# A change to a kernel

A Trainium2 kernel in raw Bass. Each change is traced through the code before it is run; then its result is given, and at the end why.

## The inputs

From the reference program:

~~~python
D_MODEL = 1024
BATCH = 1
SEQ = 512
DEPTH = 2
N_CONV_LAYERS = DEPTH // 2
N_ATTN_LAYERS = DEPTH - N_CONV_LAYERS
CONV_WIDTH = 31
WINDOW_DILATIONS = ((128, 1), (512, 4), (2048, 16))
N_GROUPS = len(WINDOW_DILATIONS)
HEADS_PER_GROUP = 8
HEAD_DIM = 128
GROUP_WIDTH = HEADS_PER_GROUP * HEAD_DIM
Q_WIDTH = N_GROUPS * GROUP_WIDTH
ATTN_OUT_WIDTH = HEADS_PER_GROUP * HEAD_DIM
ATTN_BLOCK = 128
ROPE_THETA = 500000.0
ROT_DIM = HEAD_DIM // 4
NEG_INF = -1e30
N_EXPERTS = 64
TOP_K = 8
EXPERT_DIM = 256
SHARED_DIM = 256
ROUTED_SCALE = 2.5
MOE_ROWS = 128
DEEPNORM_ALPHA = (2.0 * DEPTH) ** 0.25
DEEPNORM_BETA = (8.0 * DEPTH) ** -0.25
LN_EPS = 1e-5
kernel_name = "yoco_conformer_dilated_attn_moe"
_drawn_inputs = setup_inputs
def setup_inputs(seed: int = 0) -> dict:
    key = jax.random.key(seed)
    ks = iter(jax.random.split(key, 32))
    f32 = jnp.float32
    def nrm(shape, scale):
        return jax.random.normal(next(ks), shape, f32) * scale
    D = D_MODEL
    nA, nB = N_CONV_LAYERS, N_ATTN_LAYERS
    return {
        "x": nrm((BATCH, SEQ, D), 1.0),
        "positions": jnp.broadcast_to(jnp.arange(SEQ, dtype=jnp.int32), (BATCH, SEQ)),
        "ln1_g": 1.0 + nrm((DEPTH, D), 0.02),
        "ln1_b": nrm((DEPTH, D), 0.02),
        "ln2_g": 1.0 + nrm((DEPTH, D), 0.02),
        "ln2_b": nrm((DEPTH, D), 0.02),
        "conv_w_in": nrm((nA, D, 2 * D), D ** -0.5),
        "conv_b_in": nrm((nA, 2 * D), 0.02),
        "conv_w_dw": nrm((nA, CONV_WIDTH, D), CONV_WIDTH ** -0.5),
        "conv_b_dw": nrm((nA, D), 0.02),
        "conv_ln_g": 1.0 + nrm((nA, D), 0.02),
        "conv_ln_b": nrm((nA, D), 0.02),
        "conv_w_out": nrm((nA, D, D), D ** -0.5 * DEEPNORM_BETA),
        "conv_b_out": nrm((nA, D), 0.02),
        "w_kv": nrm((D, 2 * Q_WIDTH), D ** -0.5),
        "attn_w_q": nrm((nB, D, Q_WIDTH), D ** -0.5),
        "attn_w_o": nrm((nB, ATTN_OUT_WIDTH, D), ATTN_OUT_WIDTH ** -0.5 * DEEPNORM_BETA),
        "router_w": nrm((DEPTH, D, N_EXPERTS), D ** -0.5),
        "router_bias": nrm((DEPTH, N_EXPERTS), 0.01),
        "exp_w_gate": nrm((DEPTH, N_EXPERTS, D, EXPERT_DIM), D ** -0.5),
        "exp_w_up": nrm((DEPTH, N_EXPERTS, D, EXPERT_DIM), D ** -0.5),
        "exp_w_down": nrm((DEPTH, N_EXPERTS, EXPERT_DIM, D), EXPERT_DIM ** -0.5 * DEEPNORM_BETA),
        "sh_w_gate": nrm((DEPTH, D, SHARED_DIM), D ** -0.5),
        "sh_w_up": nrm((DEPTH, D, SHARED_DIM), D ** -0.5),
        "sh_w_down": nrm((DEPTH, SHARED_DIM, D), SHARED_DIM ** -0.5 * DEEPNORM_BETA),
    }
def setup_inputs(seed=0):
    import zlib
    import numpy as np
    out = dict(_drawn_inputs(seed))
    spreads = {}
    factors = {'conv_ln_b': 2.699, 'conv_b_in': 2.946, 'conv_ln_g': 2.91}
    for name, (base, spread) in spreads.items():
        noise = np.random.default_rng([zlib.crc32(name.encode()), seed]).standard_normal(out[name].shape)
        drawn = base * np.exp(spread * noise) if base else spread * noise
        out[name] = __import__('jax').numpy.asarray(drawn.astype(out[name].dtype))
    for name, factor in factors.items():
        out[name] = (out[name] * factor).astype(out[name].dtype)
    return out
~~~

## The kernel

This version passes the check below. Parts that the changes do not touch are left out, as marked.

~~~python
from contextlib import ExitStack
import numpy as np
import concourse.bass as bass
from concourse import mybir
# ... lines 5 to 10 stand in the diff
P = 128
D = 1024
KT = D // P
T = 512
NT = T // P
TAPS = 31
HEADS = 8
QW = 3 * D
E = 64
F = 256
TOPK = 8
OVER = 32
NB = E + OVER
CH = 2048
# ... lines 25 to 33 left out
def build(nc, x, positions, ln1_g, ln1_b, ln2_g, ln2_b, conv_w_in, conv_b_in, conv_w_dw, conv_b_dw,
          conv_ln_g, conv_ln_b, conv_w_out, conv_b_out, w_kv, attn_w_q, attn_w_o, router_w, router_bias,
          exp_w_gate, exp_w_up, exp_w_down, sh_w_gate, sh_w_up, sh_w_down, inv_freq, out):
    xrows = nc.dram_tensor("xrows", [T, D], F32, kind="Internal").ap()
    acc = nc.dram_tensor("acc", [T + P, D], F32, kind="Internal").ap()
    etab = nc.dram_tensor("etab", [2, NB], I32, kind="Internal").ap()
    stat_ex = nc.dram_tensor("stat_ex", [2, T, 2 * HEADS], F32, kind="Internal").ap()
    ctx = ExitStack()
    with ctx:
        def sb(name, shape, dt=F32):
# ... lines 44 to 53 stand in the diff
        inv_d = sb("inv_d", [P, P])
        iota_f = sb("iota_f", [P, P])
        mask_near = sb("mask_near", [P, 256])
        mask_first = sb("mask_first", [P, 256])
        mask_far = sb("mask_far", [P, 256])
        imod = sb("imod", [P, P], I32)
        RW = sb("RW", [P, 2, KT, E])
        RB = sb("RB", [P, 2, E])
        LNG = sb("LNG", [P, D])
        LNB = sb("LNB", [P, D])
        cosT = sb("cosT", [32, T])
        sinT = sb("sinT", [32, T])
# ... lines 66 to 68 left out
        IDX = sb("IDX", [P, NB], U32)
        GTAB = sb("GTAB", [P, NB])
        IDXG = sb("IDXG", [P, 2], U32)
        IDXS = sb("IDXS", [P, 2], U32)
        base1 = sb("base1", [P, E])
        over_c = sb("over_c", [P, E])
        erow = sb("erow", [1, NB], I32)
# ... lines 76 to 84 left out
        extra = sb("extra", [1, 1], I32)
        etmp = sb("etmp", [32, 2], I32)
# ... lines 87 to 89 left out
        s8i = sb("s8i", [P, NT * 8], I32)
        b8i = sb("b8i", [P, NT * 8], I32)
        p8i = sb("p8i", [P, NT * 8], I32)
# ... lines 93 to 96 left out
        cnt = sb("cnt", [E, 4])
        cntB = sb("cntB", [E, P])
        obs = sb("obs", [P, E + 1])
        tabf = sb("tabf", [P, NB])
        delta = sb("delta", [P, E])
        statN = sb("statN", [P, 2, NT, 2 * HEADS])
        statP = sb("statP", [P, 2, NT, 2 * HEADS])
# ... lines 104 to 109 stand in the diff
            if len(shape) == 2:
                return ap.rearrange("p (a b) -> p a b", a=shape[0])
            if len(shape) == 3:
                return ap.rearrange("p (a b c) -> p a b c", a=shape[0], b=shape[1])
            return ap
        HALO = TAPS - 1
        HP = big(0, KT, HALO + T)
        Y = big(4352, KT, T)
        SG = big(8448, 2, T)
        SQ = big(9472, 2, T)
        RS = big(10496, T)
        DWR = BIG[0:TAPS, 11008:11008 + D]
        ROT = BIG[0:32, 16384:16384 + 4 * T].rearrange("p (a b) -> p a b", a=4)
        POSI = BIG[0:32, 18432:18432 + T]
        BOUT = big(15360, D)
        V = BIG[:, 0:12288].rearrange("p (g n c) -> p g n c", g=3, n=NT)
        O0 = big(12288, NT, D)
        XTP = big(12288, KT, T)
        O12 = big(0, NT, D)
        QT = big(16384, 2, 2, T)
        KTT = big(18432, 2, 2, T)
        PR = big(20480, NT, 256)
        PRT = big(21504, 8, P)
        RT = BIG[0:32, 22528:22528 + 2 * T].rearrange("p (a b) -> p a b", a=2)
        OT = big(4096, HEADS, T)
        SC, BI, BR, MK, GS, GT, SLM = (big(256 * i, NT, E) for i in range(7))
        EQ = BIG[:, 2048:4096].rearrange("p (n j e) -> p n j e", n=NT, j=8)
        EG = BIG[:, 4096:6144].rearrange("p (n j e) -> p n j e", n=NT, j=8)
        PJ = big(6144, 4, P)
        RR = big(6656, 4, 2 * NB)
        SLs = big(7424, 2, F)
        UPs = big(7936, 2, F)
        HSs = big(8448, 2, F)
        HTs = big(8960, 2, F)
# ... lines 144 to 150 stand in the diff
        HTm = big(20736, 2, F)
        s_vec, s_posd, s_zero, s_etab0 = sem("vec_loaded"), sem("pos_loaded"), sem("zeros_stored"), sem("etab_head")
        s_xin = [sem(f"x_loaded{n}") for n in range(NT)]
# ... lines 154 to 164 left out
        s_mu, s_yc, s_sq, s_vm = sem("mean_ready"), sem("centred"), sem("squared"), sem("variance_steps")
        s_std, s_t, s_z = sem("conv_std"), sem("conv_normed"), sem("conv_silu")
        s_mix = [sem(f"mix{i}_product") for i in range(2)]
# ... lines 168 to 179 stand in the diff
        s_et = [sem(f"etab_stored{i}") for i in range(2)]
        s_sgu = [sem(f"shared_gate_up{i}") for i in range(2)]
        s_ssl = [sem(f"shared_silu{i}") for i in range(2)]
# ... lines 183 to 187 left out
        s_ax = [sem(f"acc_tile{i}") for i in range(2)]
        s_acc = [[sem(f"acc_stored{i}_{k}") for k in range(2)] for i in range(2)]
        s_xg0 = [sem(f"gather_cleared{i}") for i in range(2)]
# ... lines 191 to 197 stand in the diff
        s_ht = [sem(f"hidden_transposed{i}") for i in range(2)]
        s_he = [sem(f"hidden_T_copied{i}") for i in range(2)]
# ... lines 200 to 202 left out
        s_scat = [sem(f"scattered{i}") for i in range(2)]
# ... lines 204 to 211 left out
        s_ic = [sem(f"indices_copied{i}") for i in range(2)]
        s_go = [sem(f"indirect_dmas_released{i}") for i in range(2)]
# ... lines 214 to 219 left out
        def wide(src, c):
            return src[:, c * F:(c + 1) * F].rearrange("(k p) n -> p k n", p=P)
# ... lines 222 to 268 left out
        def _(sp):
            def load_chunk(i):
# ... lines 271 to 273 left out
                sp.dma_start(W[:, slot, :].rearrange("p (k n) -> p k n", k=k), src).then_inc(s_w[slot], 16)
            def ln_vectors(r):
# ... lines 276 to 278 left out
                sp.dma_start(LNG[:, :], g[r // 2:r // 2 + 1, :].broadcast_to([P, D])).then_inc(s_gb, 16)
                sp.dma_start(LNB[:, :], b[r // 2:r // 2 + 1, :].broadcast_to([P, D])).then_inc(s_gb, 16)
            def store_xrows(l):
                for n in range(NT):
                    sp.wait_ge(s_norm, 2 * NT * l + n + 1)
                    sp.dma_start(xrows[n * P:(n + 1) * P, :], X[:, n, :]).then_inc(s_xr[l], 16)
            def moe(l):
                freed = freed_first if l == 0 else freed_last
                def load(slot, e):
                    s, c = slot // 3, slot % 3
                    if c < 2:
                        src = (exp_w_gate, exp_w_up)[c][l, bass.ds(e, 1)].rearrange("e (k p) n -> p (e k) n", p=P)
                        dst = W[:, slot, :].rearrange("p (k n) -> p k n", k=KT)
                    else:
                        src = exp_w_down[l, bass.ds(e, 1)].rearrange("e (k p) n -> p (e k) n", p=P)
                        dst = W[:, slot, :].rearrange("p (k n) -> p k n", k=2)
                    sp.dma_start(dst, src).then_inc(s_mw[l][slot], 16)
                for slot in (3, 4, 5, 0, 1, 2):
                    sp.wait_ge(*freed[slot])
                    load(slot, slot // 3)
                for n in range(NT):
                    sp.wait_ge(s_ax[l], n + 1)
                    sp.dma_start(acc[n * P:(n + 1) * P, :], AXB[:, n % 2, :]).then_inc(s_acc[l][n % 2], 16)
                sp.wait_ge(s_tab[l], 2)
                sp.dma_start(etab[l, E:NB].rearrange("(a b) -> a b", b=1), etmp[:, 1:2]).then_inc(s_et[l], 16)
                sp.wait_ge(s_et[l], 16)
# ... lines 305 to 313 stand in the diff
                    load(3 * s + 2, e)
                load_gate_up(2, 0)
                with sp.Fori(0, n - 2) as it:
                    load_gate_up(it * 2 + 3, 1)
                    load_down(it * 2 + 2, 0)
                    load_gate_up(it * 2 + 4, 0)
                    load_down(it * 2 + 3, 1)
# ... lines 321 to 323 left out
                for t in range(NT):
                    if t == 0:
                        sp.wait_ge(s_scat[l], n * 32)
                    sp.dma_start(X[:, t, :], acc[t * P:(t + 1) * P, :]).then_inc(s_back[l], 16)
                return n
            for row, (v, k) in enumerate(((conv_b_in, 16), (conv_b_dw, 8), (conv_ln_g, 8), (conv_ln_b, 8))):
# ... lines 330 to 332 left out
            for n in range(NT):
                sp.dma_start(X[:, n, :], x[0, n * P:(n + 1) * P, :]).then_inc(s_xin[n], 16)
            load_chunk(0)
            load_chunk(1)
            sp.dma_start(POSI.bitcast(I32), positions.broadcast_to([32, T])).then_inc(s_posd, 16)
# ... lines 338 to 340 left out
            sp.dma_start(BOUT, conv_b_out.broadcast_to([P, D])).then_inc(s_gb, 16)
# ... lines 342 to 346 left out
            sp.dma_start(acc[T:T + P, :], XG[:, 0, :]).then_inc(s_zero, 16)
# ... lines 348 to 372 left out
            for n in range(NT):
                sp.wait_ge(s_norm, 3 * NT + n + 1)
                sp.dma_start(out[0, n * P:(n + 1) * P, :], X[:, n, :]).then_inc(s_out, 16)
# ... lines 376 to 378 left out
        def _(pool):
# ... lines 380 to 401 left out
            pool.affine_select(out=ident[:, :], in_=ident[:, :], compare_op=ALU.not_equal, fill=1.0, base=0,
                               pattern=[[-1, P]], channel_multiplier=1)
            pool.affine_select(out=before[:, :], in_=ones[:, :], compare_op=ALU.is_gt, fill=0.0, base=0,
# ... lines 405 to 421 left out
            def moe(l):
                pool.wait_ge(s_norm, 2 * NT * l + NT)
                pool.wait_ge(s_zero, 16)
                link(pool.memset(XG[:, 0:2, :], 0.0))
                for n in range(NT):
# ... lines 427 to 429 left out
                    pool.tensor_tensor(HSs[:, n % 2, :], SLs[:, n % 2, :], UPs[:, n % 2, :], ALU.mult).then_inc(s_sh[l], 1)
                    if n >= 1:
                        mix_in(l, n - 1)
                mix_in(l, NT - 1)
                pool.wait_ge(s_tab[l], 2)
# ... lines 435 to 446 stand in the diff
                    pool.wait_ge(s_yv[l], b + 1)
# ... lines 448 to 470 stand in the diff
                link(pool.tensor_scalar(AXB[:, n % 2, :], X[:, n, :], ALPHA, None, ALU.mult))
                pool.wait_ge(s_sye[l], 2 * n + 2)
                pool.tensor_tensor(AXB[:, n % 2, :], AXB[:, n % 2, :], YS[:, n % 2, :], ALU.add).then_inc(s_ax[l], 1)
# ... lines 474 to 476 left out
            for k in range(KT):
                pool.tensor_copy(XTP[:, k, :].rearrange("p (j i) -> p j i", j=NT),
                                 XT[:, k, :].rearrange("p (i j) -> p j i", j=NT)).then_inc(s_xtp, 1)
            moe(1)
        @block.scalar
        def _(act):
            A = nc.scalar.activation
            def xt_low(q):
                n = q % NT
                act.wait_ge(s_xps, q + 1)
                A(XT[:, 0:4, n * P:(n + 1) * P], PS[:, 4 + 2 * (n % 2), :].rearrange("p (k t) -> p k t", k=4),
                  ACT.Copy).then_inc(s_xta, 1)
            def norm_round(r):
                for n in range(NT):
                    act.wait_ge(s_nvar, NT * r + n + 1)
                    A(std1[:, :], mv[:, 1:2], ACT.Sqrt, bias=eps[:, :]).then_inc(s_nstd, 1)
                    if r < 3:
                        if n >= 1:
                            xt_low(NT * (r + 1) + n - 1)
                if r < 3:
# ... lines 497 to 504 stand in the diff
                        if n >= 2:
                            act.wait_ge(s_sh[l], n - 1)
                        A(SLs[:, n % 2, :], PS[:, 4 + n % 2, 0:F], ACT.Silu).then_inc(s_ssl[l], 1)
                        A(UPs[:, n % 2, :], PS[:, 4 + n % 2, F:2 * F], ACT.Copy).then_inc(s_ssl[l], 1)
                    if n >= 1:
# ... lines 510 to 513 left out
                        A(HTs[:, m % 2, :], PS[:, 6, 0:F], ACT.Copy).then_inc(s_she[l], 1)
                        for h in range(2):
                            act.wait_ge(s_sy[l], 2 * m + h + 1)
                            if m >= 2 and h == 0:
                                act.wait_ge(s_ax[l], m - 1)
# ... lines 519 to 527 stand in the diff
                def out_low(b, s):
                    act.wait_ge(s_yd[l], b + 1)
# ... lines 530 to 552 stand in the diff
            for n in range(NT):
                xt_low(n)
            act.wait_ge(s_vev, 2)
            for j in range(KT):
# ... lines 557 to 559 left out
                A(SG[:, j % 2, :], PS[:, 2 + j % 2, :], ACT.Sigmoid, bias=vecT[:, 8 + j:9 + j]).then_inc(s_sg, 1)
            act.wait_ge(s_ang, 3)
            A(sinT[:, :], ROT[:, 0, :], ACT.Sin).then_inc(s_trig, 1)
            A(cosT[:, :], ROT[:, 1, :], ACT.Sin).then_inc(s_trig, 1)
            for j in range(KT):
# ... lines 565 to 567 left out
                A(SQ[:, j % 2, :], Y[:, j, :], ACT.Square).then_inc(s_sq, 1)
            act.wait_ge(s_vm, KT)
            A(RS, PS[:, 5, :], ACT.Sqrt, bias=eps[:, :]).then_inc(s_std, 1)
            for j in range(KT):
                act.wait_ge(s_t, j + 1)
                A(Y[:, j, :], Y[:, j, :], ACT.Silu, scale=vecT[:, 24 + j:25 + j], bias=vecT[:, 32 + j:33 + j]).then_inc(s_z, 1)
# ... lines 574 to 576 left out
            for c in range(3 * 2 * NT):
                if c % 2 == 0:
                    act.wait_ge(s_v, c + 1)
                    g, hf, n = c // 8, (c // 4) % 2, c % 4
                    A(V[:, g, n, hf * 512:(hf + 1) * 512], PS[:, c % 4, :], ACT.Copy).then_inc(s_ve, 1)
            def qk_copy(i, g, par, item):
                for w, dst in enumerate((QT, KTT)):
                    act.wait_ge(s_qk, 2 * i + w + 1)
                    o = dst[:, par, item, :]
                    if g == 0:
                        A(o, PS[:, w, :], ACT.Copy).then_inc(s_qke, 1)
                    else:
                        A(o.rearrange("p (j i) -> p j i", j=NT), PS[:, w, :].rearrange("p (i j) -> p j i", j=NT),
                          ACT.Copy).then_inc(s_qke, 1)
# ... lines 591 to 599 left out
            def probs_T(u):
                act.wait_ge(s_pt, u + 1)
                A(PRT[:, 0:4, :], PS[:, 4, :].rearrange("p (k t) -> p k t", k=4), ACT.Copy).then_inc(s_pte, 1)
                A(PRT[:, 4:8, :], PS[:, 5, :].rearrange("p (k t) -> p k t", k=4), ACT.Copy).then_inc(s_pte, 1)
# ... lines 604 to 616 left out
            for d in range(2):
                act.wait_ge(s_dve_w, 2 * d + 2)
                for k in range(2):
                    A(wt[:, d, k, :, :], wt[:, d, k, :, :], ACT.Exp).then_inc(s_wexp, 1)
# ... lines 621 to 624 left out
        def _(dve):
# ... lines 626 to 631 left out
            def xt_high(q):
                n = q % NT
                dve.wait_ge(s_xps, q + 1)
                v.tensor_copy(XT[:, 4:8, n * P:(n + 1) * P],
                              PS[:, 5 + 2 * (n % 2), :].rearrange("p (k t) -> p k t", k=4)).then_inc(s_xtv, 1)
            def norm_round(r):
                dve.wait_ge(s_gb, 16 + 32 * (r + 1))
                for n in range(NT):
                    if r % 2 == 0:
# ... lines 641 to 643 left out
                        link(v.scalar_tensor_tensor(X[:, n, :].rearrange("p (a b) -> p a b", a=2),
                                                    X[:, n, :].rearrange("p (a b) -> p a b", a=2), ALPHA,
                                                    PS[:, b:b + 2, :], ALU.mult, ALU.add))
                        if l == 0:
                            link(v.tensor_tensor(X[:, n, :], X[:, n, :], BOUT, ALU.add))
                    elif n == 0:
                        dve.wait_ge(s_back[r // 2], 16 * NT)
                    for h in range(2):
                        last = v.bn_stats(bns[:, h, :], X[:, n, h * 512:(h + 1) * 512])
# ... lines 653 to 656 left out
                    link(v.tensor_scalar(X[:, n, :], X[:, n, :], mv[:, 0:1], rstd1[:, :], ALU.subtract, ALU.mult))
                    link(v.tensor_tensor(X[:, n, :], X[:, n, :], LNG[:, :], ALU.mult))
                    v.tensor_tensor(X[:, n, :], X[:, n, :], LNB[:, :], ALU.add).then_inc(s_norm, 1)
                    if r < 3 and n >= 1:
                        xt_high(NT * (r + 1) + n - 1)
                if r < 3:
                    xt_high(NT * (r + 1) + NT - 1)
# ... lines 664 to 670 stand in the diff
                    last = v.max(m8[:, n, :], BI[:, n, :])
                link(last)
# ... lines 673 to 680 stand in the diff
                link(v.tensor_scalar(grec[:, :], grec[:, :], ROUTED_SCALE, None, ALU.mult))
                link(v.tensor_tensor(GT, GS, grec[:, :].unsqueeze(2).broadcast_to([P, NT, E]), ALU.mult))
                dve.wait_ge(s_pos[l], 2)
                for k in range(3):
                    last = v.tensor_scalar(cnt[:, k:k + 1], PS[0:E, 2, 0:1], float(P * (k + 1)), None, ALU.is_gt)
# ... lines 686 to 693 stand in the diff
                link(v.scalar_tensor_tensor(SLM, pos, float(P), delta[:, :].unsqueeze(1).broadcast_to([P, NT, E]),
                                            ALU.is_ge, ALU.mult))
                link(v.tensor_tensor(SLM, SLM, pos, ALU.add))
                link(v.tensor_tensor(SLM, SLM, base1[:, :].unsqueeze(1).broadcast_to([P, NT, E]), ALU.add))
                link(v.tensor_tensor(SLM, SLM, MK, ALU.mult))
# ... lines 699 to 705 left out
                for n in range(NT):
                    last = v.tensor_tensor(EG[:, n], EQ[:, n], GT[:, n:n + 1, :].broadcast_to([P, 8, E]), ALU.mult)
                link(last)
                link(v.tensor_reduce(g8[:, :, :], EG, AXX, ALU.add))
                s8f = s8[:, :, :].rearrange("p n j -> p (n j)")
                link(v.tensor_scalar(s8i[:, :], s8f, -1.0, None, ALU.add))
# ... lines 712 to 715 left out
                for i in range(NT * 8):
# ... lines 717 to 719 left out
                    v.tensor_scalar(RR[:, i % 4, 0:NB], iota_f[:, 0:NB], b8[:, i:i + 1], pcol[:, 2 + i // 8:3 + i // 8],
                                    ALU.is_equal, ALU.mult)
                    v.tensor_scalar(RR[:, i % 4, NB:2 * NB], iota_f[:, 0:NB], b8[:, i:i + 1],
                                    g8[:, i // 8, i % 8:i % 8 + 1], ALU.is_equal, ALU.mult).then_inc(s_pj[l], 1)
                v.tensor_scalar(tabf[0:32, 0:E], obs[0:32, 1:E + 1], pcol[0:32, 0:1], 0.0,
                                ALU.is_le, ALU.add, accum_out=small[0:32, 0:1])
                link(v.tensor_scalar(small[0:1, 1:2], obs[0:1, E:E + 1], 1.0, None, ALU.add))
                link(v.tensor_scalar(small[0:1, 2:3], small[0:1, 1:2], 0.0, None, ALU.add))
                link(v.tensor_scalar(etmp[:, 1:2], small[0:32, 0:1], float(E - 1), None, ALU.min))
                link(v.tensor_scalar(etmp[0:1, 0:1], small[0:1, 2:3], 0.0, None, ALU.add))
                v.tensor_scalar(extra[0:1, 0:1], etmp[0:1, 0:1], 1, None, ALU.logical_shift_right).then_inc(s_tab[l], 1)
                dve.wait_ge(s_tb[l], NT * 8)
                link(v.tensor_scalar(tabf[:, :], PS[:, 0, 256:256 + NB], 0.0, pcol[:, 1:2],
                                     ALU.is_equal, ALU.mult))
                link(v.tensor_tensor(tabf[:, :], tabf[:, :], PS[:, 0, 256:256 + NB], ALU.add))
                link(v.tensor_copy(GTAB[:, :], PS[:, 0, 256 + NB:256 + 2 * NB]))
                v.tensor_scalar(IDX[:, :], tabf[:, :], -1.0, None, ALU.add).then_inc(s_tab[l], 1)
            def moe(l):
# ... lines 738 to 743 stand in the diff
                        dve.wait_ge(s_ht[l], b - 1)
                    v.scalar_tensor_tensor(Hm[:, s, :], SLm[:, s, :], GTAB[:, bass.ds(b, 1)], PS[:, 3 + s, F:2 * F],
                                           ALU.mult, ALU.mult).then_inc(s_hd[l], 1)
                def hidden_T(b, s):
                    dve.wait_ge(s_ht[l], b + 1)
                    v.tensor_copy(HTm[:, s, :], PS[:, 2, 0:F]).then_inc(s_he[l], 1)
                def out_high(b, s):
                    dve.wait_ge(s_yd[l], b + 1)
                    if not (isinstance(b, int) and b < 2):
                        dve.wait_ge(s_scat[l], (b - 1) * 16)
# ... lines 754 to 764 stand in the diff
                    step(it * 2, 0, True)
                    step(it * 2 + 1, 1, True)
                step(n * 2 - 2, 0, False)
                step(n * 2 - 1, 1, False)
# ... lines 769 to 772 left out
            v.tensor_scalar(mask_far[:, P:256], imod[:, :], 0.0, NEG, ALU.not_equal, ALU.mult).then_inc(s_ang, 1)
            dve.wait_ge(s_posd, 32)
            link(v.tensor_copy(ROT[:, 2, :], POSI.bitcast(I32)))
            link(v.tensor_scalar(ROT[:, 2, :], ROT[:, 2, :], invf[:, :], None, ALU.mult))
            link(v.tensor_scalar(ROT[:, 3, :], ROT[:, 2, :], float(1.0 / (2.0 * np.pi)), None, ALU.mult))
            link(v.tensor_scalar(ROT[:, 3, :], ROT[:, 3, :], MAGIC, None, ALU.add))
            link(v.tensor_scalar(ROT[:, 3, :], ROT[:, 3, :], MAGIC, None, ALU.subtract))
            for c in TWO_PI:
                link(v.scalar_tensor_tensor(ROT[:, 2, :], ROT[:, 3, :], -c, ROT[:, 2, :], ALU.mult, ALU.add))
            v.tensor_scalar(ROT[:, 0, :], ROT[:, 2, :], -PI_LO, PI_LO, ALU.max, ALU.min).then_inc(s_ang, 1)
            link(v.tensor_scalar(ROT[:, 1, :], ROT[:, 2, :], float(np.pi / 2), None, ALU.add))
            link(v.tensor_scalar(ROT[:, 3, :], ROT[:, 1, :], float(np.pi), float(-2.0 * np.pi), ALU.is_gt, ALU.mult))
            link(v.tensor_tensor(ROT[:, 1, :], ROT[:, 1, :], ROT[:, 3, :], ALU.add))
# ... lines 786 to 788 left out
            for j in range(KT):
                dve.wait_ge(s_sg, j + 1)
                v.scalar_tensor_tensor(HP[:, j, HALO:], PS[:, j % 2, :], vecT[:, j:j + 1], SG[:, j % 2, :],
                                       ALU.add, ALU.mult).then_inc(s_h, 1)
                dve.wait_ge(s_h, j + 1)
                link(v.tensor_scalar(Y[:, j, :], HP[:, j, 0:T], dwT[:, j, 0:1], vecT[:, 16 + j:17 + j], ALU.mult, ALU.add))
                for w in range(1, TAPS):
                    ins = v.scalar_tensor_tensor(Y[:, j, :], HP[:, j, w:w + T], dwT[:, j, w:w + 1], Y[:, j, :],
# ... lines 797 to 802 left out
            for j in range(KT):
                v.tensor_tensor(Y[:, j, :], Y[:, j, :], PS[:, 4, :], ALU.subtract).then_inc(s_yc, 1)
            dve.wait_ge(s_std, 1)
            link(v.reciprocal(RS, RS))
            for j in range(KT):
                dve.wait_ge(s_sq, KT)
                v.tensor_tensor(Y[:, j, :], Y[:, j, :], RS, ALU.mult).then_inc(s_t, 1)
# ... lines 810 to 819 left out
            def rotate(i, g, par, item):
                swap = list(range(16, 32)) + list(range(16))
                for w, dst in enumerate((QT, KTT)):
# ... lines 823 to 839 left out
                    v.tensor_tensor(src, RT[:, 0, :], RT[:, 1, :], ALU.add).then_inc(s_rot, 1)
            def row_max(u):
# ... lines 842 to 852 left out
                v.tensor_scalar(st[:, :, h], mx[:, :], -QSCALE, None, ALU.mult).then_inc(s_m, 1)
# ... lines 854 to 870 left out
            for d, st in enumerate((statN, statP)):
                link(v.tensor_tensor(wt[:, d, 2], st[:, 0, :, 0:HEADS], st[:, 1, :, 0:HEADS], ALU.min))
                for k in range(2):
                    v.tensor_tensor(wt[:, d, k], wt[:, d, 2], st[:, k, :, 0:HEADS], ALU.subtract).then_inc(s_dve_w, 1)
# ... lines 875 to 882 left out
            for d, o in enumerate((O0, O12)):
                for n in range(NT):
                    on = o[:, n, :].rearrange("p (h c) -> p h c", h=HEADS)
                    v.tensor_tensor(on, on, wt[:, d, 3, n, :].unsqueeze(2).broadcast_to([P, HEADS, P]),
                                    ALU.mult).then_inc(s_wts, 1)
            for c in range(2 * NT):
                d, n = c // NT, c % NT
                for hf in range(2):
# ... lines 891 to 894 left out
                    else:
# ... lines 896 to 898 left out
                        v.tensor_tensor(dst, dst, src, ALU.add).then_inc(s_ote, 1)
# ... lines 900 to 903 left out
        def _(pe):
            mm = nc.tensor.matmul
            def x_T(q):
# ... lines 907 to 914 left out
                for k in range(KT):
                    last = nc.tensor.transpose(PS[:, 4 + 2 * (n % 2) + k // 4, (k % 4) * P:(k % 4 + 1) * P],
                                               X[:, n, k * P:(k + 1) * P], ident[:, :])
                last.then_inc(s_xps, 1)
            def out_proj(l, lhs, key):
                for c in range(4):
                    landed(pe, (key, c))
                for n in range(NT):
                    if n >= 2:
                        pe.wait_ge(s_norm, 2 * NT * l + n - 1)
                    for h in range(2):
                        for k in range(KT):
                            last = mm(PS[:, 2 * (n % 2) + h, :].rearrange("p (a b) -> p a b", a=2),
                                      lhs[:, k, n * P:(n + 1) * P], pair((key, 2 * h), k), start=(k == 0), stop=(k == KT - 1))
                    last.then_inc(s_mix[l], 1)
            def moe(l):
                pe.wait_ge(s_xta, NT * (2 * l + 2))
                pe.wait_ge(s_xtv, NT * (2 * l + 2))
                pe.wait_ge(s_rw, 64)
                for n in range(NT):
# ... lines 935 to 941 stand in the diff
                        landed(pe, ("su", l))
                    if n >= 2:
                        pe.wait_ge(s_ssl[l], 2 * (n - 1))
                    for k in range(KT):
                        last = mm(PS[:, 4 + n % 2, :].rearrange("p (a b) -> p a b", a=2), XT[:, k, n * P:(n + 1) * P],
                                  pair(("sg", l), k), start=(k == 0), stop=(k == KT - 1))
                    last.then_inc(s_sgu[l], 1)
                def sh_down(n):
# ... lines 950 to 959 left out
                    for h in range(2):
                        if n >= 1:
                            pe.wait_ge(s_sye[l], 2 * (n - 1) + h + 1)
                        for k in range(2):
                            last = mm(PS[:, 7 if h == 0 else 3, :], HTs[:, n % 2, k * P:(k + 1) * P],
                                      wd[:, k, h * 512:(h + 1) * 512], start=(k == 0), stop=(k == 1))
# ... lines 966 to 972 stand in the diff
                    last = mm(PS[:, 1, n * E:(n + 1) * E], before[:, :], MK[:, n, :], start=(n == 0), stop=True)
                last.then_inc(s_pos[l], 1)
                for n in range(NT):
                    last = mm(PS[0:E, 2, 0:2], MK[:, n, :], ones[:, 0:2], start=(n == 0), stop=(n == NT - 1))
# ... lines 977 to 985 stand in the diff
                sh_down(3)
                for i in range(NT * 8):
                    pe.wait_ge(s_pj[l], i + 1)
                    mm(PS[:, 0, 256:256 + 2 * NB], PJ[:, i % 4, :], RR[:, i % 4, :], start=(i == 0),
# ... lines 990 to 992 left out
                n = pe.value_load(extra[0:1, 0:1], min_val=0, max_val=OVER // 2) + E // 2
                def rows_T(b, s, it):
                    pe.wait_ge(s_ga[l][s], it * 16 + 16)
# ... lines 996 to 1015 stand in the diff
                    if not (isinstance(b, int) and b == 0):
                        pe.wait_ge(s_he[l], b)
# ... lines 1018 to 1020 left out
                def down_proj(b, s, it):
                    pe.wait_ge(s_he[l], b + 1)
                    pe.wait_ge(s_mw[l][3 * s + 2], it * 16 + 16)
                    if not (isinstance(b, int) and b == 0):
                        pe.wait_ge(s_ya[l], b)
                        pe.wait_ge(s_yv[l], b)
                    wd = W[:, 3 * s + 2, :].rearrange("p (k n) -> p k n", k=2)
                    for h in range(2):
                        for k in range(2):
                            last = mm(PS[:, 5 + h, :], HTm[:, s, k * P:(k + 1) * P], wd[:, k, h * 512:(h + 1) * 512],
                                      start=(k == 0), stop=(k == 1))
# ... lines 1032 to 1046 stand in the diff
                    step(it * 2, 0, it, True)
                    step(it * 2 + 1, 1, it, True)
                step(n * 2 - 2, 0, n - 1, False)
                step(n * 2 - 1, 1, n - 1, False)
# ... lines 1051 to 1061 left out
            for j in range(KT):
# ... lines 1063 to 1068 left out
                for key, bank in (("a", j % 2), ("g", 2 + j % 2)):
                    for k in range(KT):
                        last = mm(PS[:, bank, :], chunk((key, m))[:, k, c:c + P], XT[:, k, :], start=(k == 0), stop=(k == KT - 1))
                last.then_inc(s_ag, 1)
            for j in range(KT):
                pe.wait_ge(s_y, j + 1)
                last = mm(PS[:, 4, :], inv_d[:, :], Y[:, j, :], start=(j == 0), stop=(j == KT - 1))
            last.then_inc(s_mu, 1)
            for j in range(KT):
                pe.wait_ge(s_sq, j + 1)
                mm(PS[:, 5, :], inv_d[:, :], SQ[:, j % 2, :], start=(j == 0), stop=(j == KT - 1)).then_inc(s_vm, 1)
# ... lines 1080 to 1198 left out
~~~

## The check

Each version is built for the chip and then run in the instruction-level simulator with its race detector on. The run must end, and the outputs must be finite and agree with the reference within bounds. A version can fail by a data race, a semaphore race, a deadlock, NaN or inf, wrong values, a read of memory that it has not written, or a refusal by the build. The simulator fills memory that was never written with NaN and refuses most reads of bytes that still belong to an earlier tile.

## Change 1, to the kernel above

~~~diff
--- before.py
+++ after.py
@@ -5,6 +5,7 @@
 F32 = mybir.dt.float32
 I32 = mybir.dt.int32
 U32 = mybir.dt.uint32
+F32R = mybir.dt.float32r
 ALU = mybir.AluOpType
 ACT = mybir.ActivationFunctionType
 AXX = mybir.AxisListType.X
@@ -44,10 +45,7 @@
             return ctx.enter_context(nc.sbuf_tensor(name, shape, dt))
         def sem(name):
             return ctx.enter_context(nc.semaphore(name))
-        X = sb("X", [P, NT, D])
-        XT = sb("XT", [P, KT, T])
         W = sb("W", [P, SLOTS, CH])
-        BIG = sb("BIG", [P, 23552])
         ident = sb("ident", [P, P])
         before = sb("before", [P, P])
         ones = sb("ones", [P, P])
@@ -104,6 +102,16 @@
         wt = sb("wt", [P, 2, 4, NT, HEADS])
         mx = sb("mx", [P, NT])
         PS = ctx.enter_context(nc.psum_tensor("PS", [P, 8, 512], F32))
+        with ExitStack() as layout:
+            def sb1(name, shape, dt=F32):
+                return layout.enter_context(nc.sbuf_tensor(name, shape, dt))
+            X = sb1("X", [P, NT, D])
+            XT = sb1("XT", [P, KT, T])
+            BIG = sb1("BIG", [P, 23552])
+        WL = [sb(f"WL{i}", [P, 2, CH], F32R) for i in range(2)]
+        WH = sb("WH", [P, 2, 2, CH], F32R)
+        XL = sb("XL", [P, 2, D], F32R)
+        XH = sb("XH", [P, 2, D], F32R)
         def big(at, *shape):
             n = int(np.prod(shape))
             ap = BIG[:, at:at + n]
@@ -144,7 +152,6 @@
         YS = big(9472, 2, D)
         AXB = big(11520, 2, D)
         XG = big(13568, 2, D)
-        XGT = big(15616, 2, KT, P)
         YB = big(17664, 2, D)
         SLm = big(19712, 2, F)
         Hm = big(20224, 2, F)
@@ -168,12 +175,12 @@
         s_res = sem("residual_added")
         s_nvar, s_nstd, s_norm = sem("norm_variance"), sem("norm_std"), sem("norm_out")
         s_xr = [sem(f"xrows_stored{i}") for i in range(2)]
-        s_rt = [sem(f"router_logits{i}") for i in range(2)]
-        s_sc = [sem(f"router_scores{i}") for i in range(2)]
-        s_mk = [sem(f"router_mask{i}") for i in range(2)]
+        s_rt = sem("router_logits")
+        s_sc = sem("router_scores")
+        s_mk = sem("router_mask")
         s_pos = [sem(f"ranks_ready{i}") for i in range(2)]
-        s_cb = [sem(f"counts_spread{i}") for i in range(2)]
-        s_ob = [sem(f"overflow_bases{i}") for i in range(2)]
+        s_cb = sem("counts_spread")
+        s_ob = sem("overflow_bases")
         s_pj = [sem(f"onehots{i}") for i in range(2)]
         s_tb = [sem(f"table_steps{i}") for i in range(2)]
         s_tab = [sem(f"tables_ready{i}") for i in range(2)]
@@ -191,7 +198,10 @@
         s_mw = [[sem(f"expert_w{i}_{k}") for k in range(SLOTS)] for i in range(2)]
         s_ga = [[sem(f"gathered{i}_{k}") for k in range(2)] for i in range(2)]
         s_tx = [sem(f"gather_transposed{i}") for i in range(2)]
-        s_te = [sem(f"gather_T_copied{i}") for i in range(2)]
+        s_xh = [sem(f"rows_high{i}") for i in range(2)]
+        s_xl = [sem(f"rows_low{i}") for i in range(2)]
+        s_wh = [sem(f"weights_high{i}") for i in range(2)]
+        s_wl = [sem(f"weights_low{i}") for i in range(2)]
         s_gu = [sem(f"gate_up{i}") for i in range(2)]
         s_sl = [sem(f"expert_silu{i}") for i in range(2)]
         s_hd = [sem(f"expert_hidden{i}") for i in range(2)]
@@ -305,9 +315,9 @@
                 n = sp.value_load(extra[0:1, 0:1], min_val=0, max_val=OVER // 2) + E // 2
                 def load_gate_up(b, s):
                     e = sp.value_load(etab[l:l + 1, bass.ds(b, 1)], min_val=0, max_val=E - 1)
-                    sp.wait_ge(s_gu[l], b - 1)
-                    load(3 * s, e)
-                    load(3 * s + 1, e)
+                    for c in range(2):
+                        sp.wait_ge(s_wl[l], b * 2 - 3 + c)
+                        load(3 * s + c, e)
                 def load_down(b, s):
                     e = sp.value_load(etab[l:l + 1, bass.ds(b, 1)], min_val=0, max_val=E - 1)
                     sp.wait_ge(s_yd[l], b - 1)
@@ -435,12 +445,28 @@
                 pool.wait_ge(s_xr[l], 16 * NT)
                 n = pool.value_load(extra[0:1, 0:1], min_val=0, max_val=OVER // 2) + E // 2
                 def gather(b, s):
+                    used64 = pool.value_load(IDX[64:65, bass.ds(b, 1)].bitcast(I32), min_val=0, max_val=T + P)
+                    used96 = pool.value_load(IDX[96:97, bass.ds(b, 1)].bitcast(I32), min_val=0, max_val=T + P)
                     pool.tensor_copy(IDXG[:, s:s + 1], IDX[:, bass.ds(b, 1)]).then_inc(s_ic[l], 1)
-                    pool.wait_ge(s_ic[l], b + 1 if isinstance(b, int) and b < 2 else b * 2 - 1)
+                    pool.wait_ge(s_ic[l], b + 1 if isinstance(b, int) and b < 3 else b * 2 - 2)
                     pool.sem_inc(s_go[l], 1)
-                    pool.indirect_dma_start(XG[:, s, :], None, xrows, bass.IndirectOffsetOnAxis(IDXG[:, s:s + 1], axis=0),
-                                            bounds_check=T - 1, oob_is_err=False).then_inc(s_ga[l][s], 16)
+                    def rows(r):
+                        pool.indirect_dma_start(XG[0:r, s, :], None, xrows,
+                                                bass.IndirectOffsetOnAxis(IDXG[0:r, s:s + 1], axis=0),
+                                                bounds_check=T - 1, oob_is_err=False).then_inc(s_ga[l][s], 16)
+                    by_size(used64, used96, rows)
+                def by_size(used64, used96, rows):
+                    with pool.If(used64 < T):
+                        with pool.If(used96 < T):
+                            rows(P)
+                        with pool.Else():
+                            rows(96)
+                        pool.sem_inc(s_go[l], 1)
+                    with pool.Else():
+                        rows(64)
                 def scatter(b, s, copies):
+                    used64 = pool.value_load(IDX[64:65, bass.ds(b, 1)].bitcast(I32), min_val=0, max_val=T + P)
+                    used96 = pool.value_load(IDX[96:97, bass.ds(b, 1)].bitcast(I32), min_val=0, max_val=T + P)
                     pool.tensor_copy(IDXS[:, s:s + 1], IDX[:, bass.ds(b, 1)]).then_inc(s_ic[l], 1)
                     pool.wait_ge(s_ic[l], copies)
                     pool.wait_ge(s_ya[l], b + 1)
@@ -448,23 +474,28 @@
                     if not (isinstance(b, int) and b == 0):
                         pool.wait_ge(s_scat[l], b * 16)
                     pool.sem_inc(s_go[l], 1)
-                    pool.indirect_dma_start(acc, bass.IndirectOffsetOnAxis(IDXS[:, s:s + 1], axis=0), YB[:, s, :], None,
-                                            compute_op=ALU.add).then_inc(s_scat[l], 16)
+                    def rows(r):
+                        pool.indirect_dma_start(acc, bass.IndirectOffsetOnAxis(IDXS[0:r, s:s + 1], axis=0), YB[0:r, s, :],
+                                                None, compute_op=ALU.add).then_inc(s_scat[l], 16)
+                    by_size(used64, used96, rows)
                 gather(0, 0)
                 gather(1, 1)
+                pool.wait_ge(s_tx[l], 1)
+                gather(2, 0)
                 for k in range(2):
                     pool.wait_ge(s_acc[l][k], 16 * NT // 2)
                 def step(b, s):
-                    pool.wait_ge(s_tx[l], b + 1)
-                    gather(b + 2, s)
-                    scatter(b, s, b * 2 + 4)
+                    pool.wait_ge(s_tx[l], b + 2)
+                    gather(b + 3, 1 - s)
+                    scatter(b, s, b * 2 + 5)
                 step(0, 0)
                 step(1, 1)
-                with pool.Fori(1, n - 1) as it:
+                with pool.Fori(1, n - 2) as it:
                     step(it * 2, 0)
                     step(it * 2 + 1, 1)
-                scatter(n * 2 - 2, 0, n * 4 - 1)
-                scatter(n * 2 - 1, 1, n * 4)
+                step(n * 2 - 4, 0)
+                for k in range(3):
+                    scatter(n * 2 - 3 + k, (1 + k) % 2, n * 4 - 2 + k)
             def mix_in(l, n):
                 if n >= 2:
                     pool.wait_ge(s_acc[l][n % 2], 16 * (n // 2))
@@ -497,8 +528,8 @@
                     xt_low(NT * (r + 1) + NT - 1)
             def moe(l):
                 act.wait_ge(s_norm, 2 * NT * l + NT)
-                act.wait_ge(s_rt[l], 1)
-                A(SC, PS[:, 0, 0:256].rearrange("p (n e) -> p n e", n=NT), ACT.Sigmoid).then_inc(s_sc[l], 1)
+                act.wait_ge(s_rt, l + 1)
+                A(SC, PS[:, 0, 0:256].rearrange("p (n e) -> p n e", n=NT), ACT.Sigmoid).then_inc(s_sc, 1)
                 for n in range(NT + 1):
                     if n < NT:
                         act.wait_ge(s_sgu[l], n + 1)
@@ -519,9 +550,15 @@
                             A(YS[:, m % 2, h * 512:(h + 1) * 512], PS[:, 7 if h == 0 else 3, :], ACT.Copy).then_inc(s_sye[l], 1)
                 act.wait_ge(s_tab[l], 2)
                 n = act.value_load(extra[0:1, 0:1], min_val=0, max_val=OVER // 2) + E // 2
-                def gather_T(b, s):
+                act.wait_ge(s_ax[l], NT)
+                act.wait_ge(s_xr[l], 16 * NT)
+                def rows_high(b, s):
                     act.wait_ge(s_tx[l], b + 1)
-                    A(XGT[:, s, :, :], PS[:, 0:2, :].rearrange("p a (k t) -> p (a k) t", k=4), ACT.Copy).then_inc(s_te[l], 1)
+                    A(XH[:, s, :], PS[:, 0:2, :].rearrange("p a t -> p (a t)"), ACT.Copy).then_inc(s_xh[l], 1)
+                def weights_high(b, s, it):
+                    for c in range(2):
+                        act.wait_ge(s_mw[l][3 * s + c], it * 16 + 16)
+                        A(WH[:, s, c, :], W[:, 3 * s + c, :], ACT.Copy).then_inc(s_wh[l], 1)
                 def silu(b, s):
                     act.wait_ge(s_gu[l], b + 1)
                     A(SLm[:, s, :], PS[:, 3 + s, 0:F], ACT.Silu).then_inc(s_sl[l], 1)
@@ -530,23 +567,25 @@
                     if not (isinstance(b, int) and b < 2):
                         act.wait_ge(s_scat[l], (b - 1) * 16)
                     A(YB[:, s, 0:512], PS[:, 5, :], ACT.Copy).then_inc(s_ya[l], 1)
-                def step(b, s, more):
+                def step(b, s, it, more):
                     if more:
-                        gather_T(b + 2, s)
+                        weights_high(b + 2, s, it + 1)
+                    if more or s == 0:
+                        silu(b + 1, 1 - s)
+                    if more:
+                        rows_high(b + 2, s)
                     out_low(b, s)
-                    if more:
-                        silu(b + 2, s)
-                gather_T(0, 0)
-                gather_T(1, 1)
+                for s in range(2):
+                    rows_high(s, s)
+                    weights_high(s, s, 0)
                 silu(0, 0)
-                silu(1, 1)
-                step(0, 0, True)
-                step(1, 1, True)
+                step(0, 0, 0, True)
+                step(1, 1, 0, True)
                 with act.Fori(1, n - 1) as it:
-                    step(it * 2, 0, True)
-                    step(it * 2 + 1, 1, True)
-                step(n * 2 - 2, 0, False)
-                step(n * 2 - 1, 1, False)
+                    step(it * 2, 0, it, True)
+                    step(it * 2 + 1, 1, it, True)
+                step(n * 2 - 2, 0, None, False)
+                step(n * 2 - 1, 1, None, False)
             act.wait_ge(s_vps, 1)
             A(vecT[:, :], PS[:, 0, 0:40], ACT.Copy).then_inc(s_vev, 1)
             A(dwT[:, :, :], PS[:, 1, 0:KT * TAPS].rearrange("p (k t) -> p k t", k=KT), ACT.Copy).then_inc(s_vev, 1)
@@ -664,7 +703,7 @@
             def route(l):
                 dve.wait_ge(s_norm, 2 * NT * l + NT)
                 dve.wait_ge(s_rw, 64)
-                dve.wait_ge(s_sc[l], 1)
+                dve.wait_ge(s_sc, l + 1)
                 rb = RB[:, l:l + 1, :].broadcast_to([P, NT, E])
                 link(v.tensor_tensor(BI, SC, rb, ALU.add))
                 for n in range(NT):
@@ -673,8 +712,8 @@
                 for n in range(NT):
                     last = v.match_replace(BR[:, n, :], m8[:, n, :], BI[:, n, :], NEG)
                 link(last)
-                v.tensor_tensor(MK, BI, BR, ALU.not_equal).then_inc(s_mk[l], 1)
-                dve.wait_ge(s_mk[l], 1)
+                v.tensor_tensor(MK, BI, BR, ALU.not_equal).then_inc(s_mk, 1)
+                dve.wait_ge(s_mk, l + 1)
                 link(v.tensor_tensor(GS, SC, MK, ALU.mult))
                 link(v.tensor_reduce(gsum[:, :], GS, AXX, ALU.add))
                 link(v.reciprocal(grec[:, :], gsum[:, :]))
@@ -686,8 +725,8 @@
                 link(last)
                 link(v.tensor_tensor(cnt[:, 3:4], cnt[:, 0:1], cnt[:, 1:2], ALU.add))
                 link(v.tensor_tensor(cnt[:, 3:4], cnt[:, 3:4], cnt[:, 2:3], ALU.add))
-                v.tensor_scalar(cntB[:, :], ones[0:E, :], cnt[:, 3:4], None, ALU.mult).then_inc(s_cb[l], 1)
-                dve.wait_ge(s_ob[l], 1)
+                v.tensor_scalar(cntB[:, :], ones[0:E, :], cnt[:, 3:4], None, ALU.mult).then_inc(s_cb, 1)
+                dve.wait_ge(s_ob, l + 1)
                 link(v.tensor_copy(obs[:, :], PS[:, 2, 128:129 + E]))
                 link(v.scalar_tensor_tensor(delta[:, :], obs[:, 0:E], float(P), over_c[:, :], ALU.mult, ALU.add))
                 pos = PS[:, 1, 0:256].rearrange("p (n e) -> p n e", n=NT)
@@ -738,6 +777,17 @@
                 route(l)
                 dve.wait_ge(s_tab[l], 2)
                 n = dve.value_load(extra[0:1, 0:1], min_val=0, max_val=OVER // 2) + E // 2
+                dve.wait_ge(s_ax[l], NT)
+                dve.wait_ge(s_xr[l], 16 * NT)
+                def rows_low(b, s):
+                    dve.wait_ge(s_xh[l], b + 1)
+                    v.tensor_tensor(XL[:, s, :], PS[:, 0:2, :].rearrange("p a t -> p (a t)"), XH[:, s, :].bitcast(F32),
+                                    ALU.subtract).then_inc(s_xl[l], 1)
+                def weights_low(b, s):
+                    for c in range(2):
+                        dve.wait_ge(s_wh[l], b * 2 + 1 + c)
+                        v.tensor_tensor(WL[s][:, c, :], W[:, 3 * s + c, :], WH[:, s, c, :].bitcast(F32),
+                                        ALU.subtract).then_inc(s_wl[l], 1)
                 def hidden(b, s):
                     dve.wait_ge(s_sl[l], b + 1)
                     if not (isinstance(b, int) and b < 2):
@@ -754,11 +804,17 @@
                     v.tensor_copy(YB[:, s, 512:D], PS[:, 6, :]).then_inc(s_yv[l], 1)
                 def step(b, s, more):
                     hidden_T(b, s)
+                    if more:
+                        weights_low(b + 2, s)
+                    if more or s == 0:
+                        hidden(b + 1, 1 - s)
+                    if more:
+                        rows_low(b + 2, s)
                     out_high(b, s)
-                    if more:
-                        hidden(b + 2, s)
+                for s in range(2):
+                    rows_low(s, s)
+                    weights_low(s, s)
                 hidden(0, 0)
-                hidden(1, 1)
                 step(0, 0, True)
                 step(1, 1, True)
                 with dve.Fori(1, n - 1) as it:
@@ -935,7 +991,7 @@
                     for k in range(KT):
                         last = mm(PS[:, 0, n * E:(n + 1) * E], XT[:, k, n * P:(n + 1) * P], RW[:, l, k, :],
                                   start=(k == 0), stop=(k == KT - 1))
-                last.then_inc(s_rt[l], 1)
+                last.then_inc(s_rt, 1)
                 def sh_gate_up(n):
                     if n == 0:
                         landed(pe, ("sg", l))
@@ -966,7 +1022,7 @@
                         last.then_inc(s_sy[l], 1)
                 sh_gate_up(0)
                 sh_gate_up(1)
-                pe.wait_ge(s_mk[l], 1)
+                pe.wait_ge(s_mk, l + 1)
                 for n in range(NT):
                     for m in range(n):
                         mm(PS[:, 1, n * E:(n + 1) * E], ones[:, :], MK[:, m, :], start=(m == 0), stop=False)
@@ -977,9 +1033,9 @@
                 last.then_inc(s_pos[l], 1)
                 sh_down(0)
                 sh_gate_up(2)
-                pe.wait_ge(s_cb[l], 1)
+                pe.wait_ge(s_cb, l + 1)
                 mm(PS[:, 2, 128:128 + E], cntB[:, :], before[0:E, 0:E], start=True, stop=True)
-                mm(PS[:, 2, 128 + E:130 + E], cntB[:, :], ones[0:E, 0:2], start=True, stop=True).then_inc(s_ob[l], 1)
+                mm(PS[:, 2, 128 + E:130 + E], cntB[:, :], ones[0:E, 0:2], start=True, stop=True).then_inc(s_ob, 1)
                 sh_down(1)
                 sh_gate_up(3)
                 sh_down(2)
@@ -996,20 +1052,22 @@
                     if isinstance(b, int) and b == 0:
                         pass
                     else:
-                        pe.wait_ge(s_te[l], b)
+                        pe.wait_ge(s_xl[l], b)
                     for k in range(KT):
                         last = nc.tensor.transpose(PS[:, k // 4, (k % 4) * P:(k % 4 + 1) * P],
                                                    XG[:, s, k * P:(k + 1) * P], ident[:, :])
                     last.then_inc(s_tx[l], 1)
-                def gate_up(b, s, it):
-                    pe.wait_ge(s_te[l], b + 1)
-                    pe.wait_ge(s_mw[l][3 * s], it * 16 + 16)
-                    pe.wait_ge(s_mw[l][3 * s + 1], it * 16 + 16)
+                def gate_up(b, s):
+                    pe.wait_ge(s_xl[l], b + 1)
+                    pe.wait_ge(s_wl[l], b * 2 + 2)
                     if not (isinstance(b, int) and b < 2):
                         pe.wait_ge(s_hd[l], b - 1)
                     for k in range(KT):
-                        last = mm(PS[:, 3 + s, :].rearrange("p (a b) -> p a b", a=2), XGT[:, s, k, :],
-                                  W[:, 3 * s:3 * s + 2, k * F:(k + 1) * F], start=(k == 0), stop=(k == KT - 1))
+                        xh, xl = XH[:, s, k * P:(k + 1) * P], XL[:, s, k * P:(k + 1) * P]
+                        wh, wl = WH[:, s, :, k * F:(k + 1) * F], WL[s][:, :, k * F:(k + 1) * F]
+                        for i, (a, w) in enumerate(((xh, wh), (xh, wl), (xl, wh))):
+                            last = mm(PS[:, 3 + s, :].rearrange("p (a b) -> p a b", a=2), a, w,
+                                      start=(k == 0 and i == 0), stop=(k == KT - 1 and i == 2))
                     last.then_inc(s_gu[l], 1)
                 def hidden_T(b, s):
                     pe.wait_ge(s_hd[l], b + 1)
@@ -1032,15 +1090,14 @@
                     last.then_inc(s_yd[l], 1)
                 def step(b, s, it, more):
                     hidden_T(b, s)
+                    if more or s == 0:
+                        gate_up(b + 1, 1 - s)
                     if more:
                         rows_T(b + 2, s, it + 1)
                     down_proj(b, s, it)
-                    if more:
-                        gate_up(b + 2, s, it + 1)
                 rows_T(0, 0, 0)
                 rows_T(1, 1, 0)
-                gate_up(0, 0, 0)
-                gate_up(1, 1, 0)
+                gate_up(0, 0)
                 step(0, 0, 0, True)
                 step(1, 1, 0, True)
                 with pe.Fori(1, n - 1) as it:
~~~

### Trace

1. The diff in order:
   - `F32R` is added.
   - X, XT and BIG move into an `ExitStack` that closes. WL, WH, XL and XH are then allocated, and XGT goes.
   - Five per-layer semaphore pairs become single ones. s_te goes; s_xh, s_xl, s_wh and s_wl arrive.
   - SP's `load_gate_up` waits on s_wl.
   - Pool gathers three blocks ahead, with DMAs of 64, 96 or 128 rows under `If`.
   - ACT makes the high parts, DVE the low parts, and PE issues three matmuls per k. PE, ACT and DVE steps are reordered.

2. Layout. X is 4·1024 = 4096 words per partition, XT is 8·512 = 4096, and BIG is 23552, adjacent and last. After the stack closes, WL0 (2·2048 = 4096) falls on X, WL1 on XT, WH (8192) on BIG 0..8192, XL (2048) on BIG 8192..10240 and XH (2048) on BIG 10240..12288. This supposes the freed space is reused in order, which is the evident purpose. The new tensors end inside BIG, so the peak does not grow.

3. Which MoE buffers lie beneath:
   - WH covers SC through SLM, EQ, EG, PJ, RR, SLs and UPs slot 0.
   - XL covers UPs slot 1, HSs, HTs and part of YS.
   - XH slot 0 is 10240..11264, inside YS (9472..11520).
   - XH slot 1 is 11264..12288, which covers the end of YS and 768 words of AXB slot 0 (11520..12544).
   - XG begins at 13568 and is clear.

4. Question: are the routing buffers dead when ACT writes WH? ACT has `act.wait_ge(s_tab[l], 2)`. The second increment is DVE's last table instruction, which follows `dve.wait_ge(s_tb[l], NT * 8)`, so PE has finished with PJ and RR. This closes.

5. Question: are X, XT and the shared buffers dead? `s_ax[l], NT` means Pool has added tile 3, which needs tile 3's YS, hence its `s_sye`, HTs, HSs and XT matmuls. `s_xr[l], 16 * NT` covers the stores from X. DVE has both waits before WL, ACT before XH. Engine accesses to those buffers are covered.

6. AXB is also read by DMA: `sp.dma_start(acc[n * P:(n + 1) * P, :], AXB[:, n % 2, :]).then_inc(s_acc[l][n % 2], 16)`, issued after s_ax reaches n+1. Slot 0 is read for n = 0 and n = 2. Question: does anything make ACT wait for tile 2's read, that is s_acc[l][0] = 32?
   - s_ax = 4 says Pool wrote tile 3. `mix_in` waits `s_acc[l][n % 2], 16 * (n // 2)`: n = 2 needs s_acc[0] ≥ 16 (tile 0), n = 3 needs s_acc[1] ≥ 16 (tile 1). Neither covers tile 2.
   - ACT's stream is then rows_high(0,0), weights_high(0,0,0), rows_high(1,1). The waits are s_tx ≥ 1, s_mw slots 0 and 1 ≥ 16, and s_tx ≥ 2. Those weight loads were issued before the acc stores.
   - s_tx ≥ 2 comes from PE's rows_T(1), which waits s_ga[1] ≥ 16 and s_xl ≥ 1. s_xl(0) depends on s_xh(0).
   - s_ga[1] comes from gather(1,1). Pool before it waits s_tab, s_xr and s_ic. The Pool lines `for k in range(2): pool.wait_ge(s_acc[l][k], 16 * NT // 2)` stand after gather(2,0), later than gather(1,1).
   - SP itself waits on s_et after the stores, not s_acc, and that store is a separate DMA. The Trainium skill's DMA page says completion is not FIFO per issuing engine and that only a DMA's full semaphore count shows it finished.

   So no chain puts the read of tile 2 before `A(XH[:, s, :], ...)` with s = 1. The two touch BIG 11520..12288 on all 128 partitions, in both layers. In time the store probably ends first, but no semaphore says so.

7. Pool counts. gather(0), (1), (2) wait s_ic 1, 2, 3. step(0): gather(3) waits 4, scatter(0) waits 5. step(1): gather(4) waits 6, scatter(1) waits 7. The step at b = 2n−4: gather(2n−1) waits 4n−4, scatter waits 4n−3, then 4n−2, 4n−1, 4n. gather(b+3, 1−s) waits s_tx b+2, so the former user of its XG and IDXG slot is done. Each `If` path issues one DMA of +16. Rows left out keep finite stale data with gate 0 and are not scattered. Closed.

8. Slot reuse in the pipeline. WH[s] for b+2 is written after silu(b), so gate_up(b) is complete, which itself waited for s_wl 2b+2 and thus for DVE's reads. WL[s] for b+2 follows hidden_T(b), later than gate_up(b). XH and XL follow likewise. rows_T(b) waits s_xl ≥ b, so banks 0 and 1 are free; ACT and DVE read them in turn through s_xh. Ordered.

9. Loads. load_gate_up(2) waits s_wl ≥ 1 then 2, DVE's two reads for block 0; b = 3 waits 3 and 4. Those reads follow ACT's through s_wh. Cycle test: step(0) needs weights for block 2, which need only s_wl of block 0; load_down(2) needs s_yd = 1 from down_proj(0), reached without block 3. No cycle.

10. Operands: both matmul inputs are float32r, stationary 128 columns, moving 2·256 = 512, one bank. The DVE subtract takes one PSUM input. The single semaphores count l+1, each incremented once per layer. X and BIG handles are used after their context closes; addresses were already given, though whether the builder objects cannot be told here.

11. Forecast: the build should succeed and values would mostly be right, but ACT's write of XH slot 1 over AXB slot 0 is unordered with the store DMA of acc tile 2. The expected first failure is a data race there, in layer 0. The remaining doubt is whether the detector judges order or actual overlap in time.

Verdict before the run: it fails with a data race (chance of passing: 22 in 100).

### Result

The version failed with a data race.

~~~text
RaceCondition: Single-core race (core 0)
WRITE(XH) without proper synchronization with prior op READ(BIG) that updates acc_stored0_0 to 32, but this WRITE only waited on acc_stored0_0 >= 16. The prior op is SDMA packets on HWDGE queue of SP (qSPDynamicHW) engines 0,1,2,3,4,5,6,7,8,9,10,11,12,13,14,15 (#50 on engine 0).
Prior Instruction I-127 :  SP DMACopy wait:S[acc_tile0]>=3 out=[dt.float32@acc_set+262144:[[1024, 128], [1, 1024]]] in=[dt.float32@BIG_set+11520:[[23552, 128], [1, 1024]]] queue=qSPDynamicHW mode=Copy oob_is_err=True cce_op=AluOpType.bypass single_packet=False ant_dge_precooked=True  update:S[acc_stored0_0]+=16
Current Instruction I-2772 : ACT Activation wait:S[gather_transposed0]>=2 out=[dt.float32r@XH_set+1024:[[2048, 128], [1, 1024]]] in=[dt.float32@PS_set:[[4096, 128], [1, 1024]], 0, 1, 0] func=ActivationFunctionType.Copy  update:S[rows_high0]++1
~~~

## Trying a fix

Step 6 holds: I-127 is SP's store of acc tile 2 from AXB slot 0 (BIG+11520), raising acc_stored0_0 to 32, and I-2772 is the `rows_high(1, 1)` write at XH+1024. ACT must itself wait for 32, in both layers.

~~~diff
--- before.py
+++ after.py
@@ -553,4 +553,5 @@
                 act.wait_ge(s_ax[l], NT)
                 act.wait_ge(s_xr[l], 16 * NT)
+                act.wait_ge(s_acc[l][0], 16 * NT // 2)
                 def rows_high(b, s):
                     act.wait_ge(s_tx[l], b + 1)
~~~

Tiles 0 and 2 add 16 each, so `16 * NT // 2` is 32 and covers every read of AXB slot 0; XH ends at 12288, before slot 1 at 12544. The stores precede the SP work that depends on ACT's expert loop, so no cycle is expected. No space is added. A second fault may remain in left-out lines, in the branch-dependent Pool releases, or in the float32r values. Chance of passing: 80 in 100.

The patched version passed the check.

The pass confirms that the wait for 32 closes the reported pair in both layers and brings no deadlock; the patched version was not run on a chip. It cures the fault and keeps the whole change. Placed before `rows_high(0, 0)`, it also holds back that write and `weights_high(0, 0, 0)`, which lie clear of AXB, so their possible overlap with tile 2's store is given up.

## Why change 1 failed

The deciding rule is that a write over a store's source must be ordered after the store's reads. By the Trainium skill's DMA page the store's full count shows that it has finished; here that is 32, and ACT's write was ordered only after 16. A later packet's write in the same ring also comes after an earlier packet's read, but nothing that this ACT write waits for comes after SP's `etab` store, so that gives no order here. In the earlier kernel XGT lay at 15616, clear of AXB, which ends at 13568, so ACT's gather copies needed no wait on these stores. A chip has the same unordered pair; an overlap in time there is not run.

The trace in hindsight. Step 6 decided it, with the 16 against 32 on `s_acc[l][0]` and the second `rows_high`, as the message reports; its 768 words follow from the layout, since the message does not print the overlap. The message bears out step 2's supposition that XH falls inside BIG. The failure also settles step 11's doubt, since the detector judges order by semaphore counts, and step 10's, since the late use of the BIG handle built and ran. The patched version's pass agrees with steps 7 to 9, which found no other fault. "In time the store probably ends first" stays a guess.

To carry over. When a new buffer is laid over old ones, list every DMA that still reads the old bytes and find what orders those reads before the first new write, most plainly the DMA's full completion count; a wait that says the bytes were produced does not say that the store has read them.
